# A change to a kernel

A Trainium2 kernel in Tile. Each change is traced through the code before it is run; then its result is given, and at the end why.

## The inputs

From the reference program:

~~~python
D_MODEL = 2048
BATCH = 1
SEQ = 512
DEPTH = 1
DEC_BATCH = 1
DEC_SEQ = 64
PAST_LEN = 512
CHUNK = 64
N_HEADS = 8
HEAD_DIM = 128
ATTN_W = N_HEADS * HEAD_DIM
CONV_GROUPS = 8
CONV_CH = D_MODEL - ATTN_W
CONV_WIDTH = 3
IN_COLS = 3 * ATTN_W + 3 * CONV_CH
D_FF = ((8 * D_MODEL + 3 * 256 - 1) // (3 * 256)) * 256
QBLOCK = 128
EPS = 1e-6
kernel_name = "stick_breaking_shortconv_hybrid_stream_step"
_drawn_inputs = setup_inputs
def setup_inputs(seed: int = 0) -> dict:
    key = jax.random.key(seed)
    ks = jax.random.split(key, 20)
    f32 = jnp.float32
    nrm = lambda k, shape, s: jax.random.normal(k, shape, f32) * s
    return {
        "x_prompt": nrm(ks[0], (BATCH, SEQ, D_MODEL), 1.0),
        "x_sample": nrm(ks[1], (DEC_BATCH, DEC_SEQ, D_MODEL), 1.0),
        "cache_k": nrm(ks[2], (DEPTH, DEC_BATCH, PAST_LEN, N_HEADS, HEAD_DIM), 1.0),
        "cache_v": nrm(ks[3], (DEPTH, DEC_BATCH, PAST_LEN, N_HEADS, HEAD_DIM), 1.0),
        "state_conv": nrm(ks[4], (DEPTH, DEC_BATCH, CONV_WIDTH - 1, CONV_CH), 1.0),
        "g_norm1": 1.0 + nrm(ks[5], (DEPTH, D_MODEL), 0.01),
        "w_in": nrm(ks[6], (DEPTH, D_MODEL, IN_COLS), D_MODEL ** -0.5),
        "g_q": 1.0 + nrm(ks[7], (DEPTH, HEAD_DIM), 0.01),
        "g_k": 1.0 + nrm(ks[8], (DEPTH, HEAD_DIM), 0.01),
        "conv_w": nrm(ks[9], (DEPTH, CONV_WIDTH, CONV_CH), CONV_WIDTH ** -0.5),
        "g_attn_out": 1.0 + nrm(ks[10], (DEPTH, ATTN_W), 0.01),
        "g_conv_out": 1.0 + nrm(ks[11], (DEPTH, CONV_CH), 0.01),
        "w_out": nrm(ks[12], (DEPTH, D_MODEL, D_MODEL), D_MODEL ** -0.5),
        "g_norm2": 1.0 + nrm(ks[13], (DEPTH, D_MODEL), 0.01),
        "w_gate": nrm(ks[14], (DEPTH, D_MODEL, D_FF), D_MODEL ** -0.5),
        "w_up": nrm(ks[15], (DEPTH, D_MODEL, D_FF), D_MODEL ** -0.5),
        "w_down": nrm(ks[16], (DEPTH, D_FF, D_MODEL), D_FF ** -0.5),
    }
def setup_inputs(seed=0):
    import zlib
    import numpy as np
    out = dict(_drawn_inputs(seed))
    spreads = {}
    factors = {'g_norm1': 3.739,
     'g_q': 8.0,
     'g_k': 5.404,
     'g_attn_out': 47.129,
     'g_conv_out': 43.536,
     'g_norm2': 31.593,
     'state_conv': 3.977}
    for name, (base, spread) in spreads.items():
        noise = np.random.default_rng([zlib.crc32(name.encode()), seed]).standard_normal(out[name].shape)
        drawn = base * np.exp(spread * noise) if base else spread * noise
        out[name] = __import__('jax').numpy.asarray(drawn.astype(out[name].dtype))
    for name, factor in factors.items():
        out[name] = (out[name] * factor).astype(out[name].dtype)
    return out
~~~

## The kernel

This version passes the check below. Parts that the changes do not touch are left out, as marked.

~~~python
import heapq
import math
from contextlib import ExitStack
import concourse.bass as bass
import concourse.tile as tile
from concourse import mybir
from concourse.masks import make_identity
from concourse._compat import with_exitstack
F32 = mybir.dt.float32
F32R = mybir.dt.float32r
AF = mybir.ActivationFunctionType
ALU = mybir.AluOpType
PSUM = bass.MemoryType.PSUM
P = 128
TP = 512
TS = 64
T = TP + TS
HALF = T // 2
HALVES = ((0, HALF), (HALF, T))
BK = 32
D = 2048
KD = D // P
NH = 8
AW = NH * P
NG = 8
CW = NG * P
FF = 5632
NFF = FF // P
CH = 4
EPS = 1e-6
NEG = -1.0e30
QB = TP // P
NP = KD // 2
NFP = NFF // 2
DC = D // 256
SLOTS = 7
FORMS = 7
DOWN = (
# ... lines 39 to 44 left out
HEADS_A = (
# ... lines 46 to 49 left out
NA = len(HEADS_A)
def down_calls():
    done, calls, gone = [0] * DC, [], 0
    for d, a, b in DOWN:
        assert done[d] == a and b <= gone + SLOTS
        done[d] = b
        calls.append([p + SLOTS for p in range(gone, min(done)) if p + SLOTS < NFP])
        gone = min(done)
    assert gone == NFP
    return calls
class Pipeline:
    def __init__(self):
        self.now, self.seq, self.heap = 0, 0, []
    def spawn(self, gen, delay=0):
        self.seq += 1
        heapq.heappush(self.heap, (self.now + delay, self.seq, gen))
    def run_due(self):
        while self.heap and self.heap[0][0] <= self.now:
            gen = heapq.heappop(self.heap)[2]
            try:
                self.spawn(gen, next(gen))
            except StopIteration:
                pass
    def tick(self):
        self.now += 1
        self.run_due()
    def flush(self):
        while self.heap:
            self.now = max(self.now, self.heap[0][0])
            self.run_due()
# ... lines 80 to 86 left out
):
# ... lines 88 to 92 left out
    yp, ys = y_prompt[0], y_sample[0]
# ... lines 94 to 96 left out
    const = ctx.enter_context(tc.tile_pool(name="const", bufs=1, side="left"))
    wpool = ctx.enter_context(tc.tile_pool(name="wpool", bufs=2, side="left"))
    rpool = ctx.enter_context(tc.tile_pool(name="rpool", bufs=1, side="left"))
    tmp = tc.alloc_tile_pool(name="tmpa", bufs=2, side="left")
    rpad = ctx.enter_context(tc.tile_pool(name="rpad", bufs=1, side="right"))
    rpad.tile([P, 56], F32, name="rpad_t")
    ypool = tc.alloc_tile_pool(name="ypool", bufs=1, reuse_waits="tile", side="right")
    tpool = tc.alloc_tile_pool(name="tpool", bufs=1, reuse_waits="tile", side="right")
    xpool = tc.alloc_tile_pool(name="xpool", bufs=1, side="right")
    lpool = tc.alloc_tile_pool(name="lpool", bufs=1, reuse_waits="tile", side="left")
# ... lines 107 to 112 left out
    ps_pj = ctx.enter_context(tc.tile_pool(name="ps_pj", bufs=3, space=PSUM))
    ps_z = tc.alloc_tile_pool(name="ps_z", bufs=1, space=PSUM)
    def misc(name):
        return ps_z.tile([P, 512], F32, tag="misc", name=name, bufs=2)
# ... lines 117 to 121 left out
    UNITS = {n - NA: (kind, i, 0, NP) for n, (kind, i) in enumerate(HEADS_A)}
    gu = [(kind, fp, 0, NP) for fp in range(NFP) for kind in ("gate", "up")]
    NGU = len(gu)
    calls = down_calls()
    gu += [("down", d, a, b - a) for d, a, b in DOWN]
    NU = len(gu)
# ... lines 128 to 130 left out
    raw_tile = {"A": wpool.tile([P, 2, 2048], F32, tag="raw", name="raw_a", bufs=1)}
    def weight_raw(i):
        src, nk, ncol = specs[i]
        raw = raw_tile["A"][:, i % 2, : nk * ncol]
        return raw, raw.rearrange("p (k c) -> p k c", k=nk), src
    def weight_split(i):
        nk, ncol = specs[i][1:]
        hi = wpool.tile([P, 2048], F32R, tag="whi", name=f"whi{i}")[:, : nk * ncol]
        lo = wpool.tile([P, 2048], F32R, tag="wlo", name=f"wlo{i}")[:, : nk * ncol]
        ready.append((hi.rearrange("p (k c) -> p k c", k=nk), lo.rearrange("p (k c) -> p k c", k=nk)))
        return hi, lo
    def weight_parts(raw, hi, lo, a, b, lo_eng):
        nc.scalar.copy(out=hi[:, a:b], in_=raw[:, a:b])
        lo_eng.tensor_tensor(out=lo[:, a:b], in0=raw[:, a:b], in1=hi[:, a:b].bitcast(F32), op=ALU.subtract)
    raws = {}
    def load_weight():
        i = len(raws)
        raws[i], raw3, src = weight_raw(i)
        nc.sync.dma_start(out=raw3, in_=src)
    def split_weight(lo_eng):
        raw = raws[len(ready)]
        n = specs[len(ready)][1] * specs[len(ready)][2]
        hi, lo = weight_split(len(ready))
        for a in range(0, n, 1024):
            weight_parts(raw, hi, lo, a, a + 1024, lo_eng)
# ... lines 156 to 160 left out
        def pieces_of(j):
            hi, lo = weight_split(j)
            for a in range(0, 2048, 512):
                weight_parts(raws[j][:, :2048], hi, lo, a, a + 512, nc.vector)
                yield 7
# ... lines 166 to 178 left out
    def product(ps, whi, wlo, csl, frame, nk, a, b):
        for k in range(nk):
            xhi, xlo = frame(k)
            for n, (w_, x_) in enumerate(((whi, xhi), (wlo, xhi), (whi, xlo))):
                mm(ps, w_[:, k, csl], x_[:, a:b], start=(k == 0 and n == 0), stop=(k == nk - 1 and n == 2))
            pipe.tick()
    def split(hi, lo, src, lo_eng=None):
        cast = nc.scalar.copy(out=hi, in_=src)
        (lo_eng or nc.vector).tensor_tensor(out=lo, in0=src, in1=hi.bitcast(F32), op=ALU.subtract)
        return cast.ins
    def parts(name, bufs=2):
        t = tmp.tile([P, 2, HALF], F32R, tag="hl", name=name, bufs=bufs)
        return t[:, 0], t[:, 1]
    ident = const.tile([P, P], F32, name="ident")
    make_identity(nc, ident)
    oner = const.tile([P, P], F32R, name="oner")
    nc.vector.tensor_scalar(out=oner, in0=ident, scalar1=0.0, scalar2=1.0, op0=ALU.mult, op1=ALU.add)
    rows = {}
    def load_vectors():
        r0 = 0
        for name, ap, n in (("gq", g_q[0], 1), ("gk", g_k[0], 1),
                            ("ga", g_attn_out[0], NH), ("gc", g_conv_out[0], NG),
                            ("cw", conv_w[0].rearrange("w d -> (w d)"), 3 * NG),
                            ("st", state_conv[0, 0].rearrange("w d -> (w d)"), 2 * NG), ("g2", g_norm2[0], KD)):
            rows[name] = r0
            nc.sync.dma_start(out=vraw[r0 : r0 + n, :], in_=ap.rearrange("(r c) -> r c", c=P))
            r0 += n
    g1c = const.tile([P, KD], F32, name="g1c")
    vec = const.tile([P, P], F32, name="vec")
    gqs = const.tile([P, 1], F32, name="gqs")
    def turn_vectors(ps):
        nc.tensor.transpose(ps[:, :P], vraw, ident)
        nc.vector.tensor_copy(vec, ps[:, :P])
        nc.vector.tensor_scalar(out=gqs, in0=vec[:, rows["gq"] : rows["gq"] + 1], scalar1=1.0 / math.sqrt(P),
                                scalar2=None, op0=ALU.mult)
    epsc = const.tile([P, 1], F32, name="epsc")
    nc.vector.memset(epsc, EPS)
    def col(name, i=0):
        return vec[:, rows[name] + i : rows[name] + i + 1]
    def rsqrt_mean(dst, src, n, width):
        ms = tmp.tile([P, HALF], F32, tag="ms", name="ms", bufs=1)[:, :width]
        y = tmp.tile([P, HALF], F32, tag="acc", name="y", bufs=1)[:, :width]
        t = tmp.tile([P, HALF], F32, tag="t", name="t", bufs=1)[:, :width]
        nc.vector.tensor_scalar(out=ms, in0=src, scalar1=1.0 / n, scalar2=EPS, op0=ALU.mult, op1=ALU.add)
        nc.scalar.activation(out=y, in_=ms, func=AF.Ln)
        nc.scalar.activation(out=y, in_=y, func=AF.Exp, scale=-0.5)
        nc.vector.tensor_tensor(out=t, in0=y, in1=y, op=ALU.mult)
        nc.vector.scalar_tensor_tensor(out=t, in0=t, scalar=-0.5, in1=ms, op0=ALU.mult, op1=ALU.mult)
        nc.vector.scalar_tensor_tensor(out=dst, in0=t, scalar=1.5, in1=y, op0=ALU.add, op1=ALU.mult)
    def channel_sums(src_hi, src_lo, a, b, name):
        ps = misc(name)[:, : b - a]
        mm(ps, oner, src_hi, start=True, stop=False)
        mm(ps, oner, src_lo, start=False, stop=True)
        return ps
# ... lines 233 to 235 left out
    def room(n, c):
        if c is not None:
            return [h for h in free if h == ("AB"[c], n % 2)]
        if UNITS[n][3] <= 4:
            lone = [h for h in free if (h[0], 1 - h[1]) not in free]
            return (lone or free)[-1:]
        both = [[(t, 0), (t, 1)] for t in "AB" if (t, 0) in free and (t, 1) in free]
        return both[0] if both else []
    hold = []
    def source(n, c):
        kind, i, a, m = UNITS[n]
        if n >= 0:
            w = {"gate": w_gate, "up": w_up, "down": w_down}[kind]
            c0 = 2 * i * P + (c or 0) * P
        else:
            w, c0 = w_in, {"qk": c * AW + i * P, "v": 2 * AW + (2 * i + c) * P, "gb": 3 * AW + (2 * i + c) * P,
                           "gh": 3 * AW + (1 + c) * CW + i * P}[kind]
        wide_ = P if c is not None else 2 * P
        return w[2 * a * P : 2 * (a + m) * P, c0 : c0 + wide_].rearrange("(k p) c -> p k c", p=P), wide_, m
# ... lines 255 to 276 left out
    def weight_sums(n):
        st, m, tt = unit[n], UNITS[n][3], nc.vector.tensor_tensor
        st["a21"], st["a22"] = (region[n, 1][0][:, :, q, :] for q in range(2))
        st["s1"] = spool[0].tile([P, NP, P], F32, tag="s1", name="s1")[:, :m]
# ... lines 281 to 291 left out
    def prepare(n, p_):
# ... lines 293 to 302 left out
        src = {1: "a11", 2: "a12", 3: "a12", 4: "a22", 5: "s1", 6: "a11", 7: "a21"}[p_]
        slot_turn[0] += 1
        whl = wpool.tile([P, 2, NP, P], F32R, tag=("whi", "wlo")[slot_turn[0] % 2], name="whl")[:, :, :m]
# ... lines 306 to 325 left out
    def one_sum(n):
        st = unit[n]
        if "sums" not in st:
            st["sums"] = weight_sums(n)
        st["summed"] = next(st["sums"]) or 0
    def multiply(ps, n, p_, start):
        whl, xs_ = operand.pop((n, p_)), frames(n, p_)
        for j, (xh, xl) in enumerate(xs_):
            for q, (w_, x_) in enumerate(((0, xh), (1, xh), (0, xl))):
                mm(ps, whl[:, w_, j, :], x_, start=(start and j == 0 and q == 0),
                   stop=(j == len(xs_) - 1 and q == 2), skip_group_check=True)
            pipe.tick()
    def frames(n, p_):
        kind, _, a, m = UNITS[n]
        if n < 0:
            return [a_frame(p_, j) for j in range(NP)]
        if kind == "down":
            return [(slots[a + j][p_ - 1][:, 0, :], slots[a + j][p_ - 1][:, 1, :]) for j in range(m)]
        if p_ < 3:
            return h2a[p_ - 1 :: 2]
        if p_ == 3:
            return b22s
        return [(frame_sum(p_, j, 0), frame_sum(p_, j, 1)) for j in range(m)]
    def run(n, p_, early=False):
        st = unit[n]
        kind, fp = UNITS[n][:2]
        def kept(tag):
            t = tmp.tile([P, HALF], F32, tag=tag, name="part", bufs=1)
            nc.scalar.copy(out=t, in_=st["y"])
            return t
        def done(c, i, ps, part=None):
            if n < 0:
                a_finish(n, c, i, ps, part)
            elif kind != "down":
                finish(kind, fp, c, i, ps, part)
            elif n in last:
                store_y(n, c, i)
# ... lines 363 to 378 left out
        if p_ == 1:
            st["y"] = ps_pj.tile([P, HALF], F32, tag="pj", name="psy")
            multiply(st["y"], n, 1, True)
            st["p1"] = kept("ms")
        elif p_ == 2:
            x = ps_z.tile([P, 512], F32, tag="z0", name="psx2")[:, :HALF]
            multiply(x, n, 2, True)
            if n == 0:
                def later_done():
                    yield 6
                    done(0, 0, x, st["p1"])
# ... lines 390 to 398 left out
        elif p_ == 7:
            st["w"] = ps_z.tile([P, 512], F32, tag=f"z{n % 2 + 1}", name="psw")[:, :HALF]
# ... lines 401 to 413 left out
        elif p_ == 3 and early:
            st["v"] = ps_pj.tile([P, HALF], F32, tag="pj", name="psv")
# ... lines 416 to 426 left out
    b11 = xpool.tile([P, NP, 2, HALF], F32R, name="b11")
    bod = xpool.tile([P, NP, 2, 2, HALF], F32R, name="bod")
    b12a = lpool.tile([P, NP - 1, 2, HALF], F32R, tag="rb", name="b12a")
    b12b = lpool.tile([P, 2, HALF], F32R, tag="s1", name="b12b")
    vecs = lpool.tile([P, T + 4], F32, tag="u", name="vecs")
# ... lines 432 to 435 left out
    UW = T + 4
    def a_frame(p_, j):
        if p_ == 1:
            t = b11[:, j]
        elif p_ in (2, 3):
            t = bod[:, j, p_ - 2]
        elif p_ in (5, 6):
            t = t12a[j][:, p_ - 5]
        else:
            t = t34a[j][:, {7: 0, 4: 1}[p_]]
        return t[:, 0, :], t[:, 1, :]
    R1 = None
    XCH = ((0, 1), (1, 2)) + tuple((k, k + 2) for k in range(2, KD, 2))
    xin, xsn = {}, {}
    def load_x(c):
        k0, k1 = XCH[c]
        j, o = k0 // 2, k0 % 2 * 4 * P
        if o == 0:
            xin[f"t{j}"] = tpool.tile([P, 8 * P], F32, tag=f"t{j}", name=f"xin{j}")
        xin[c] = xin[f"t{j}"][:, o : o + 4 * (k1 - k0) * P].rearrange("p (i c) -> p i c", i=4)
        nc.sync.dma_start(out=xin[c], in_=xp[:, k0 * P : k1 * P].rearrange("(i p) c -> p i c", p=P))
    def load_s(c, queue=nc.sync):
        t = tmp.tile([P, 2, HALF], F32, tag="hl", name="xsn", bufs=3).rearrange("p i t -> p (i t)")
        xsn[c] = t[:TS, : 4 * P]
        queue.dma_start(out=xsn[c], in_=xs[:, 4 * c * P : 4 * (c + 1) * P])
    stp = {}
    banks = {}
    def turn_x(kt, low=None):
# ... lines 464 to 466 left out
        psx = ps_z.tile([P, 512], F32, tag=f"z{kt % 2}", name=f"psx{kt}")
# ... lines 468 to 480 left out
        if q == 0:
            stp[j] = ypool.tile([P, 2, T], F32, tag=f"y{j}", name=f"st{j}")
# ... lines 483 to 498 left out
    def x_sums(j, tag):
# ... lines 500 to 502 left out
        b11s = tmp.tile([P, HALF], F32, tag="ms", name="b11s", bufs=1)
        b22s = tmp.tile([P, HALF], F32, tag="t", name="b22s", bufs=1)
        nc.scalar.activation(out=b11s, in_=ev[:, :HALF], func=AF.Copy, scale=ge)
        nc.scalar.activation(out=b22s, in_=od[:, HALF:], func=AF.Copy, scale=go)
        ta, tb = (tmp.tile([P, 2, HALF], F32, tag=tag, name="tab", bufs=3 if tag == "hl" else 2) for _ in range(2))
# ... lines 508 to 514 left out
    def x_parts(j):
        ta, tb = tabs.pop(j)
        two = t12a[j] = tpool.tile([P, 2, 2, HALF], F32R, tag=f"t{j}", name=f"t12a_{j}")
        split(two[:, :, 0, :], two[:, :, 1, :], ta)
        t34a[j] = ypool.tile([P, 2, 2, HALF], F32R, tag=f"y{j}", name=f"t34a_{j}")
        split(t34a[j][:, :, 0, :], t34a[j][:, :, 1, :], tb)
    def square(src, acc, eng):
        if eng is nc.vector:
            eng.scalar_tensor_tensor(out=src, in0=src, scalar=1.0, in1=src, op0=ALU.mult, op1=ALU.mult, accum_out=acc)
        else:
            eng.activation(out=src, in_=src, func=AF.Square, accum_out=acc)
    def x_squares(j):
        for c in ((0, 1) if j == 0 else (j + 1,)):
            for i in range(4):
                square(xin[c][:, i, :], ssx[:, i, c : c + 1], nc.vector if i == 3 else nc.scalar)
    def store_x(j):
        nc.sync.dma_start(out=xt_dram[2 * j : 2 * j + 2].rearrange("k p t -> p k t"), in_=stp[j])
    def e_tile(name):
        return tmp.tile([P, 2, HALF], F32, tag="e", name=name).rearrange("p i t -> p (i t)")
    def hl_tile(name):
        return tmp.tile([P, 2, HALF], F32, tag="hl", name=name, bufs=3).rearrange("p i t -> p (i t)")
    LAG = 3
    with tc.manual_schedule(engines={mybir.EngineType.Activation, mybir.EngineType.DVE, mybir.EngineType.SP}):
        wv = {}
        def raw0(q):
            return raw_tile["A"][:, q // 2, q % 2 * 1024 : (q % 2 + 1) * 1024]
        def load_wv(v, q, a=0, b=4):
            c0 = 2 * AW + 2 * v * P
            nc.sync.dma_start(out=raw0(q).rearrange("p (k c) -> p k c", k=4)[:, a:b],
                              in_=w_in[(4 * q + a) * P : (4 * q + b) * P, c0 : c0 + 2 * P]
                              .rearrange("(k p) c -> p k c", p=P))
        def split_wv(v, q, a=0, b=4):
            if q % 2 == 0 and a == 0:
                wv[v, q // 2] = [wpool.tile([P, 2048], F32R, tag=tag, name=tag) for tag in ("whi", "wlo")]
            a, b = 256 * a, 256 * b
            hi, lo = (t[:, q % 2 * 1024 : (q % 2 + 1) * 1024][:, a:b] for t in wv[v, q // 2])
            if v == q == a == 0:
                nc.vector.tensor_copy(hi, raw0(q)[:, a:b])
                return lambda: nc.vector.tensor_tensor(out=lo, in0=raw0(q)[:, a:b], in1=hi.bitcast(F32), op=ALU.subtract)
            split(hi, lo, raw0(q)[:, a:b])
# ... lines 555 to 578 left out
        v0ps = [[ps_pj.tile([P, HALF], F32, tag="pj", name="pj") if (c, i) != (1, 1) else
                 ps_z.tile([P, 512], F32, tag="z2", name="pjz")[:, :HALF] for i in range(2)] for c in range(2)]
        def step0(v, banks_, kt):
            for c in range(2):
                for i in range(2):
                    if kt % 2:
                        t = bod[:, kt // 2, i]
                    else:
                        t = b11[:, kt // 2] if i == 0 else b12a[:, kt // 2] if kt < KD - 2 else b12b
                    for n, (w_, x_) in enumerate(((0, 0), (1, 0), (0, 1))):
                        w3 = wv[v, kt // 8][w_].rearrange("p (k c) -> p k c", k=8)
                        mm(banks_[c][i], w3[:, kt % 8, c * P : (c + 1) * P], t[:, x_, :], start=(kt == 0 and n == 0),
                           stop=(kt == KD - 1 and n == 2))
# ... lines 592 to 630 left out
        v1ps = [[(ps_z.tile([P, 512], F32, tag=f"z{c + 1}", name="pjz") if c == i else misc("pjm"))[:, :HALF]
                 for i in range(2)] for c in range(2)]
        load_columns([("A", 0)])
        R1 = rpool.tile([P, T], F32, tag="R", name="R1", bufs=2)
        def row_pieces():
            return [(i * P, P if i < 4 else TS) for i in range(5)]
# ... lines 637 to 660 left out
    e1 = [lpool.tile([P, UW - 2], F32, tag=f"c{c}", name="E1")[:, :T] for c in range(2)]
# ... lines 662 to 664 left out
    def first_scale():
        yield 5
        psr, psv = (ps_z.tile([P, 512], F32, tag=tag, name=name) for tag, name in (("z1", "ps_r1"), ("z2", "ps_vec")))
# ... lines 668 to 678 left out
    def plain_tokens(E, h, lag):
        yield lag
        pa = misc("tok_p")
        for i in range(4):
            nc.tensor.transpose(pa[:, i * P : (i + 1) * P], E[:, i * P : (i + 1) * P], ident)
        t = hl_tile("tokp")[:, :TP].rearrange("p (i d) -> p i d", d=P)
        for i in range(4):
# ... lines 686 to 689 left out
        pb = misc("tok_q")
        nc.tensor.transpose(pb[:TS, :P], E[:, TP:T], ident)
        tz = hl_tile("toks")[:TS, :P]
        nc.scalar.activation(out=tz, in_=pb[:TS, :P], func=AF.Copy, scale=rst[:TS, 4:5])
        nc.sync.dma_start(out=vs[:, h, :], in_=tz)
        nc.sync.dma_start(out=v_dram[h][TP:], in_=tz)
    def tokens(E, dst, dst_s, dram, lag):
        yield lag
        t = hl_tile("tok")
        nc.vector.transpose(out=t, in_=E)
        for g in range(0, P, BK):
            rows = t[g : g + BK].rearrange("j (t c) -> j t c", c=BK)
            for b, to in ((TP, dst), (T, dram)):
                if to is not None:
                    nc.sync.dma_start(out=to[:, g : g + BK].rearrange("(t j) c -> j t c", j=BK),
                                      in_=rows[:, : b // BK])
        for a in range(TP, T, BK):
            nc.sync.dma_start(out=dst_s[a - TP : a - TP + BK].rearrange("j (g c) -> g j c", c=BK), in_=t[:, a : a + BK])
    def last_tokens(E, dst, dst_s, dram, lag):
        yield lag
        pa = misc("tok_a")
        for i in range(4):
            nc.tensor.transpose(pa[:, i * P : (i + 1) * P], E[:, i * P : (i + 1) * P], ident)
        ta = hl_tile("tok")[:, :TP]
        nc.scalar.copy(out=ta, in_=pa)
# ... lines 715 to 719 left out
        pb = misc("tok_b")
        nc.tensor.transpose(pb[:, :P], E[:, T - P : T], ident)
        tb = hl_tile("tokz")[:, :P]
        nc.scalar.copy(out=tb, in_=pb[:, :P])
# ... lines 724 to 728 left out
    cstate = rpool.tile([P, 2, 2, NG], F32, name="cstate")
    def pieces(a, b):
        return ((a, min(b, TP), 0),) + (((TP, b, 2),) if b > TP else ())
    def normed(n, h, c, a, b, s2, E):
        yield 12 if n == -2 else 24 if n == 4 - NA else 20
# ... lines 734 to 749 left out
    def group_scale(acc_, bufs):
        for a, b in HALVES:
            ss = misc("ssg")[:, :HALF]
            mm(ss, oner.bitcast(F32), acc_[:, a:b], start=True, stop=True)
            yt = tmp.tile([P, 2, HALF], F32, tag="hl", name="ytg", bufs=bufs)
# ... lines 755 to 762 left out
    def a_finish(n, c, i, ps, part):
        if UNITS[n][0] == "gb" and c == i == 0:
            def later():
                yield 12
                a_done(n, c, i, ps, part)
            pipe.spawn(later())
        else:
            a_done(n, c, i, ps, part)
    def a_done(n, c, i, ps, part):
        kind, g = UNITS[n][:2]
        a, b = HALVES[i]
        if kind in ("v", "qk"):
            if (n, c) not in etile:
                etile[n, c] = (lpool.tile([P, UW - 2], F32, tag=f"c{n + 2}", name="E2")[:, :T]
                               if n > -3 and c == 0 else e_tile(f"E{n}"))
            E = etile[n, c]
# ... lines 779 to 783 left out
            if kind == "qk":
                sq = hl_tile("sq")[:, :HALF] if c == i == 1 else bank
                s2 = tmp.tile([P, 2, HALF], F32R, tag="hl", name="s2", bufs=3)
# ... lines 787 to 796 left out
        if kind == "gh":
            if g not in ctile:
                ctile[g] = lpool.tile([P, UW - 2], F32, tag=f"c{g % 2}", name="c")
            cg = ctile[g]
            seen[n, i] = seen.get((n, i), 0) + 1
            if seen[n, i] == 1:
                nc.vector.tensor_tensor(out=cg[:, a:b], in0=ps, in1=part, op=ALU.add)
                nc.vector.tensor_tensor(out=cg[:, a:b], in0=cg[:, a:b], in1=R1[:, a:b], op=ALU.mult)
                nc.gpsimd.tensor_tensor(out=cg[:, a:b], in0=cg[:, a:b], in1=R1[:, a:b], op=ALU.mult)
                return
            if g not in utile:
                utile[g] = lpool.tile([P, UW], F32, tag="u", name="u")
                nc.gpsimd.memset(utile[g][:, 0:2], 0.0)
                for r in range(2):
                    nc.gpsimd.tensor_copy(utile[g][:, TP + 2 + r : TP + 3 + r], col("st", r * NG + g))
            u = utile[g]
            if part is not None:
# ... lines 814 to 821 left out
            if seen[n] == 2:
                nc.gpsimd.tensor_copy(cstate[:, 0, :, g], u[:, TP : TP + 2])
                nc.gpsimd.tensor_copy(cstate[:, 1, :, g], u[:, UW - 2 : UW])
                nc.scalar.activation(out=cg, in_=u[:, 0 : UW - 2], func=AF.Copy, scale=col("cw", g))
                for r in (1, 2):
                    nc.vector.scalar_tensor_tensor(out=cg, in0=u[:, r : UW - 2 + r], scalar=col("cw", r * NG + g),
                                                   in1=cg, op0=ALU.mult, op1=ALU.add)
                for p0, p1, o in pieces(0, T):
                    nc.gpsimd.tensor_tensor(out=cg[:, p0 + o : p1 + o], in0=cg[:, p0 + o : p1 + o], in1=R1[:, p0:p1],
                                            op=ALU.mult)
            return
# ... lines 833 to 835 left out
        m = tmp.tile([P, 2, HALF], F32R, tag="hl", name="mc", bufs=3)
        src = ps
# ... lines 838 to 843 left out
        if not accc:
            accc.append(rpool.tile([P, T], F32, tag="R", name="accc", bufs=2))
# ... lines 846 to 848 left out
        else:
            nc.scalar.activation(out=sq, in_=o_, func=AF.Square)
            nc.gpsimd.tensor_tensor(out=accc[0][:, a:b], in0=accc[0][:, a:b], in1=sq, op=ALU.add)
        nc.scalar.activation(out=m[:, 0], in_=o_, func=AF.Copy, scale=col("gc", g))
        nc.vector.scalar_tensor_tensor(out=m[:, 1], in0=o_, scalar=col("gc", g), in1=m[:, 0].bitcast(F32),
# ... lines 854 to 858 left out
    raw_tile["B"] = lpool.tile([P, 2, 2048], F32, tag="rb", name="raw_b")
# ... lines 860 to 869 left out
    def mixed_conv(k):
        return mixc[:, k, 0, :], mixc[:, k, 1, :]
    for k_ in range(2, 4):
        prepare(*order[k_])
    for k_, (n, p_) in enumerate(order):
# ... lines 875 to 881 left out
        if (n, p_) == (-1, 3):
            xpool.release()
            cpool = tc.alloc_tile_pool(name="cpool", bufs=1, reuse_waits="tile", side="right")
            mixc = cpool.tile([P, NG, 2, T], F32R, name="mixc")
# ... lines 886 to 889 left out
        if (n, p_) == (-1, 7):
            first = next_weight(), ps_pj.tile([P, HALF], F32, tag="pj", name="pjo")
# ... lines 892 to 894 left out
    bpool = tc.alloc_tile_pool(name="bpool", bufs=1, reuse_waits="tile", side="left")
    qf, kf = (bpool.tile([P, T], F32, name=name) for name in ("qf", "kf"))
    qh, ql, kh, kl = (bpool.tile([P, TP], F32R, name=name) for name in ("qh", "ql", "kh", "kl"))
    cK = bpool.tile([P, 4, P], F32, name="cK")
    ws = bpool.tile([P, 320], F32, name="ws")
    kcT = bpool.tile([P, TP], F32, name="kcT")
    neg1r, trir = (bpool.tile([P, P], F32R, name=name) for name in ("neg1r", "trir"))
    m01, mneg = (bpool.tile([P, P], F32, name=name) for name in ("m01", "mneg"))
    s01, sneg = (bpool.tile([P, TS], F32, name=name) for name in ("s01", "sneg"))
    cV = bpool.tile([P, 4, P], F32, name="cV")
    vtok = bpool.tile([P, 5, P], F32, name="vtok")
    sph, spl = (bpool.tile([P, T], F32R, name=name) for name in ("sph", "spl"))
    pr0, pr2 = (bpool.tile([P, n], F32, name=name) for name, n in (("pr0", TP), ("pr2", 384)))
    ph0, pl0 = (bpool.tile([P, TP], F32R, name=name) for name in ("ph0", "pl0"))
    ph1, pl1, s0h, s0l = (bpool.tile([P, 384], F32R, name=name) for name in ("ph1", "pl1", "s0h", "s0l"))
    vz = bpool.tile([P, 2, P], F32R, name="vz")
    def load_qk(h):
        nc.sync.dma_start(out=qf, in_=qk_dram[h, 0])
        nc.sync.dma_start(out=kf, in_=qk_dram[h, 1])
    def split_qk():
        split(qh, ql, qf[:, :TP])
        split(kh, kl, kf[:, :TP])
    def load_cached_keys(h):
        nc.sync.dma_start(out=cK, in_=ck[:, h, :].rearrange("(i p) d -> p i d", p=P))
    def fetch_v(h):
        first = nc.sync.dma_start(out=vtok[:, 4], in_=v_dram[h][T - P :])
        with tc.issue_after(first.ins):
            nc.sync.dma_start(out=vtok[:, :4], in_=v_dram[h][:TP].rearrange("(i p) d -> p i d", p=P))
        nc.sync.dma_start(out=cV, in_=cv[:, h, :].rearrange("(i p) d -> p i d", p=P))
# ... lines 924 to 926 left out
    fetch_v(0)
    nc.vector.tensor_scalar(out=neg1r, in0=ident, scalar1=0.0, scalar2=-1.0, op0=ALU.mult, op1=ALU.add)
    onef = oner.bitcast(F32)
    neg1f = neg1r.bitcast(F32)
    nc.gpsimd.affine_select(out=m01, in_=neg1f, compare_op=ALU.is_ge, fill=0.0, base=0,
                            pattern=[[-1, P]], channel_multiplier=1)
    nc.vector.tensor_copy(trir, m01)
    trif = trir.bitcast(F32)
    nc.gpsimd.affine_select(out=m01, in_=onef, compare_op=ALU.is_ge, fill=0.0, base=-1,
                            pattern=[[1, P]], channel_multiplier=-1)
    nc.vector.tensor_scalar(out=mneg, in0=m01, scalar1=-NEG, scalar2=NEG, op0=ALU.mult, op1=ALU.add)
    nc.gpsimd.affine_select(out=s01, in_=onef[:, :TS], compare_op=ALU.is_ge, fill=0.0, base=TS - 1,
                            pattern=[[1, TS]], channel_multiplier=-1)
    nc.gpsimd.memset(s01[:TS, :], 0.0)
    nc.vector.tensor_scalar(out=sneg, in0=s01, scalar1=-NEG, scalar2=NEG, op0=ALU.mult, op1=ALU.add)
    x2t = []
    PLAIN = 4
    def load_x2():
        j = len(x2t)
        if j < NP:
            x2t.append(ypool.tile([P, 2, T], F32, tag=f"y{j}", name=f"x2_{j}"))
            if j >= PLAIN:
                nc.sync.dma_start(out=x2t[j], in_=xt_dram[2 * j : 2 * j + 2].rearrange("k p t -> p k t"))
# ... lines 950 to 952 left out
    for h in range(NH):
        t = tpool.tile([P, 2, T], F32R, tag=f"t{h}", name=f"mixa{h}")
        mixa.append((t[:, 0, :], t[:, 1, :]))
    def x2(kt):
        return x2t[kt // 2][:, kt % 2, :]
    def out_proj(frame, R, after=None, before=None, first=None):
        for c in range(D // 256):
# ... lines 960 to 963 left out
            for j in range(2):
                kt = 2 * c + j
                for a, b in HALVES:
                    if first and kt == a == 0:
                        ps = first[1]
                    else:
                        ps = ps_pj.tile([P, HALF], F32, tag="pj", name="pjo")
# ... lines 971 to 974 left out
                    def finish_out(wait, ps=ps, kt=kt, a=a, b=b):
                        yield wait
                        nc.vector.tensor_tensor(out=ps, in0=ps, in1=R[:, a:b], op=ALU.mult)
                        nc.vector.tensor_tensor(out=x2(kt)[:, a:b], in0=ps, in1=x2(kt)[:, a:b], op=ALU.add)
                    pipe.spawn(finish_out(3 if after and kt == a == 0 else 0))
                    pipe.run_due()
                if first and j and c < PLAIN:
                    nc.gpsimd.dma_start(out=x2t[c], in_=xt_dram[2 * c : 2 * c + 2].rearrange("k p t -> p k t"),
                                        accum_op=ALU.add)
                if after:
                    after(kt)
    def state_out():
        yield 9
        pst = misc("ps_state")
        nc.tensor.transpose(pst[:32, :P], cstate.rearrange("p a r g -> p (a r g)"), ident)
        cst = rpool.tile([32, P], F32, name="cst")
        nc.scalar.copy(out=cst, in_=pst[:32, :P])
        nc.sync.dma_start(out=conv_prompt[0, 0].rearrange("r (g c) -> (r g) c", c=P), in_=cst[:16, :])
        nc.sync.dma_start(out=conv_sample[0, 0].rearrange("r (g c) -> (r g) c", c=P), in_=cst[16:, :])
    def softplus(dst, ps, scratch):
        nc.scalar.activation(out=scratch, in_=ps, func=AF.Abs)
        nc.scalar.activation(out=scratch, in_=scratch, func=AF.Exp, scale=-1.0)
        nc.scalar.activation(out=scratch, in_=scratch, func=AF.Ln, bias=1.0)
        nc.vector.scalar_tensor_tensor(out=dst, in0=ps, scalar=0.0, in1=scratch, op0=ALU.max, op1=ALU.add)
    kw = dict(start=False, skip_group_check=True)
    bt = {}
    def open_b():
        bt["accA"] = rpool.tile([P, T], F32, tag="R", name="accA", bufs=2)
        hl = [tmp.tile([P, 2, HALF], dt, tag="hl", name="hbl", bufs=3).rearrange("p i t -> p (i t)") for dt in (F32, F32, F32R)]
        e_, v_ = (tmp.tile([P, 2, HALF], F32R, tag="e", name="hbe").rearrange("p i t -> p (i t)")[:, :512] for _ in range(2))
        bt["pr"], bt["sp"] = [pr0, hl[0][:, :384], pr2], hl[1]
        bt["s1h"], bt["s1l"] = (hl[2][:, q * 256 : (q + 1) * 256] for q in range(2))
        bt["ph"], bt["pl"] = [ph0, ph1, e_[:, :256]], [pl0, pl1, e_[:, 256:]]
        v_ = v_.rearrange("p (f i d) -> p f i d", f=2, d=P)
        bt["vh"], bt["vl"] = ([v_[:, f, 0], v_[:, f, 1], vz[:, f]] for f in range(2))
        bt["v2"] = v_
    def split_v():
        split(bt["v2"][:, 0], bt["v2"][:, 1], vtok[:, 0:2, :])
        split(bt["vh"][2], bt["vl"][2], vtok[:, 2, :])
    def keys_cached(h):
        kc = ps_pj.tile([P, 512], F32, tag="pj", name="kc")
        for i in range(4):
            nc.tensor.transpose(kc[:, i * P : (i + 1) * P], cK[:, i, :], ident)
        nc.scalar.copy(out=kcT, in_=kc)
        if h + 1 < NH:
            load_cached_keys(h + 1)
    width = (512, 384, 256)
    full = (512, 384, 384)
    def attend(h):
# ... lines 1024 to 1026 left out
        def scores(i):
            kk, q0 = slice(i * P, (i + 1) * P), i * P
            if i == 3:
                mm(zb[i], kf[:, kk], qf[:, q0:TP], stop=False, **kw)
                return
            for n, (a_, b_) in enumerate(((kh, qh), (kl, qh), (kh, ql))):
                mm(zb[i], a_[:, kk], b_[:, q0:TP], start=(n == 0), stop=False, skip_group_check=True)
        for b in (2, 1, 0):
            z[b] = ps_z.tile([P, 512], F32, tag=f"z{b}", name=f"z{b}")
# ... lines 1036 to 1043 left out
            for i in blocks:
                nc.gpsimd.tensor_tensor(out=pb[i][:, :P], in0=pb[i][:, :P], in1=m01, op=ALU.mult)
            split(ph[b], pl[b], pr[b][:, : width[b]])
            if b == 2:
                nc.gpsimd.tensor_tensor(out=pb[2][:, P:], in0=pb[2][:, P:], in1=pb[3], op=ALU.add)
                split(s1h, s1l, pb[2])
            if b == 1:
                nc.gpsimd.tensor_tensor(out=pb[1][:, P:], in0=pb[1][:, P:], in1=pb[2], op=ALU.add)
                split(s0h, s0l, pb[1])
            yield 3 if b else 1
# ... lines 1054 to 1061 left out
        softplus(sp[:, :320], zs[:, :320], sp[:, :320])
        nc.gpsimd.tensor_tensor(out=sp[:, 256:320], in0=sp[:, 256:320], in1=s01, op=ALU.mult)
        sums = sp[:, 320:]
        nc.gpsimd.tensor_copy(sums[:, 192:256], sp[:, 256:320])
        for b in (2, 1, 0):
            nc.gpsimd.tensor_tensor(out=sums[:, b * TS : (b + 1) * TS], in0=sums[:, (b + 1) * TS : (b + 2) * TS],
                                    in1=sp[:, (b + 1) * TS : (b + 2) * TS], op=ALU.add)
        yield 8
        if h == 0:
            split_v()
        def sample_weights():
            mm(zs[:, :320], trir, sph[:, :320], stop=False, **kw)
            mm(zs[:, :320], trir, spl[:, :320], stop=False, **kw)
            mm(zs[:, :256], neg1r, sph[:, 320:], stop=False, **kw)
            mm(zs[:, :256], neg1r, spl[:, 320:], stop=True, **kw)
            nc.vector.scalar_tensor_tensor(out=zs[:, 256:320], in0=zs[:, 256:320], scalar=0.0, in1=sneg,
                                           op0=ALU.min, op1=ALU.add)
            nc.scalar.activation(out=ws, in_=zs[:, :320], func=AF.Exp)
        def weights(b):
            for i in ((2, 3) if b == 2 else (b,)):
                nc.vector.scalar_tensor_tensor(out=zb[i][:, :P], in0=zb[i][:, :P], scalar=0.0, in1=mneg,
                                               op0=ALU.min, op1=ALU.add)
            nc.scalar.activation(out=pr[b][:, : full[b]], in_=z[b][:, : full[b]], func=AF.Exp)
            return split(ph[b], pl[b], pr[b][:, : width[b]])
# ... lines 1086 to 1113 left out
        sq = [tmp.tile([P, HALF], F32, tag=tag, name="sqa", bufs=1) for tag in ("ms", "t")]
        def squares(q):
            a, b = HALVES[q]
            if h == 0:
                nc.gpsimd.tensor_copy(accA[:, a:b], sq[q])
            else:
                eng = nc.vector if h == NH - 1 else nc.gpsimd
                eng.tensor_tensor(out=accA[:, a:b], in0=accA[:, a:b], in1=sq[q], op=ALU.add)
        def mixed(ps, a, b):
            nc.scalar.activation(out=hi[:, a:b], in_=ps, func=AF.Copy, scale=ga)
            nc.vector.scalar_tensor_tensor(out=lo[:, a:b], in0=ps, scalar=ga, in1=hi[:, a:b].bitcast(F32),
                                           op0=ALU.mult, op1=ALU.subtract)
        yield 2
        vh, vl = bt["vh"], bt["vl"]
        po = ps_pj.tile([P, 512], F32, tag="pj", name="po")
        mm(po[:, 384:512], vtok[:, 3, :], pb[3], start=True, stop=False, skip_group_check=True)
        for i in (2, 1, 0):
            for n, (a_, b_) in enumerate(((vh, ph), (vl, ph), (vh, pl))):
                mm(po[:, i * P : 512], a_[i], b_[i][:, : 512 - i * P], stop=(i == 0 and n == 2), **kw)
            if i == 2:
                yield 3
                sample_weights()
            elif i == 1:
                yield 3
        mixed(po, 0, TP)
        nc.scalar.activation(out=sq[0], in_=po[:, :HALF], func=AF.Square)
        squares(0)
        nc.scalar.activation(out=sq[1][:, : TP - HALF], in_=po[:, HALF:], func=AF.Square)
        yield 1
        os_ = zs[:, 384 : 384 + TS]
# ... lines 1144 to 1152 left out
    PERIOD = 29
    def heads():
        yield 9
        open_b()
        yield 3
        for h in range(NH):
            pipe.spawn(attend(h))
            yield PERIOD
# ... lines 1161 to 1168 left out
    tmp = tc.alloc_tile_pool(name="tmp", bufs=2, reuse_waits="tile", side="left")
    lpad = tc.alloc_tile_pool(name="lpad", bufs=1, side="left")
    lpad.tile([P, 64], F32, name="lpad_t")
    pipe.spawn(group_scale(accA, 2), 9)
    h2pool = tc.alloc_tile_pool(name="h2pool", bufs=1, reuse_waits="tile", side="left")
    SB = 2 * FORMS
    h2s = [h2pool.tile([P, n * SB, HALF], F32R, tag=f"s{n}", name=f"h2_s{n}") for n in (2, 1)]
    h2z = h2pool.tile([P, 3 * KD - 3 * SB, HALF], F32R, tag="z", name="h2_z")
# ... lines 1177 to 1180 left out
    w2pool = tc.alloc_tile_pool(name="w2pool", bufs=1, reuse_waits="tile", side="left")
    spool[0] = w2pool
    raw_tile["B"] = w2pool.tile([P, 2, 2048], F32, name="raw_b")
    w2pool.tile([P, NP, P], F32, tag="s1", name="s1_0")
    apool = tc.alloc_tile_pool(name="apool", bufs=1, reuse_waits="tile", side="left")
    acc2 = [apool.tile([P, HALF], F32, name=f"acc2_{i}") for i in range(2)]
    wanted += [(0, 1), (1, 1), (0, 0), (1, 0)] + [(n, c) for n in range(2, NGU) for c in range(2)]
    wanted += [(n, None) for n in range(NGU, NU)]
    down = {}
    t12_dram = tc.dram_tile([2, NP - 1, P, 2, HALF], F32, name="t12_dram")
    t34 = []
    def frame_sums(j):
        ev, od = x2(2 * j), x2(2 * j + 1)
        ge, go = col("g2", 2 * j), col("g2", 2 * j + 1)
        b11 = tmp.tile([P, HALF], F32, tag="ms", name="b11", bufs=1)
        b22 = tmp.tile([P, HALF], F32, tag="t", name="b22", bufs=1)
        nc.scalar.activation(out=b11, in_=ev[:, :HALF], func=AF.Copy, scale=ge)
        nc.scalar.activation(out=b22, in_=od[:, HALF:], func=AF.Copy, scale=go)
        t1, t2 = (tmp.tile([P, HALF], F32, tag="y", name="ta") for _ in range(2))
        t3, t4 = (tmp.tile([P, HALF], F32, tag="r", name="tb") for _ in range(2))
        nc.vector.scalar_tensor_tensor(out=t1, in0=ev[:, HALF:], scalar=ge, in1=b11, op0=ALU.mult, op1=ALU.subtract)
        z = j == NP - 1
        (nc.vector if z else nc.gpsimd).tensor_tensor(out=t2, in0=b22, in1=t1, op=ALU.subtract)
        nc.vector.scalar_tensor_tensor(out=t3, in0=ev[:, HALF:], scalar=ge, in1=b22, op0=ALU.mult, op1=ALU.subtract)
        yield 4
        nc.vector.scalar_tensor_tensor(out=t4, in0=od[:, :HALF], scalar=go, in1=t2, op0=ALU.mult, op1=ALU.subtract)
        for q, t in enumerate((t1, t2)):
            form = down["t12z"][:, q] if z else tmp.tile([P, 2, HALF], F32R, tag="hl", name="t12f")
# ... lines 1209 to 1212 left out
        t34.append(ypool.tile([P, 2, 2, HALF], F32R, tag=f"y{j}", name=f"t34_{j}"))
        for q, t in enumerate((t3, t4)):
            split(t34[j][:, q, 0], t34[j][:, q, 1], t)
    def after_b2(kt):
        for i, (a, b) in enumerate(HALVES):
# ... lines 1218 to 1225 left out
            else:
                sq = tmp.tile([P, HALF], F32, tag="sq", name="sq2")
                nc.scalar.activation(out=sq, in_=src, func=AF.Square)
                nc.gpsimd.tensor_tensor(out=acc2[i], in0=acc2[i], in1=sq, op=ALU.add)
        if kt % 2:
            nc.sync.dma_start(out=x2_dram[kt - 1 : kt + 1].rearrange("k p t -> p k t"), in_=x2t[kt // 2])
# ... lines 1232 to 1237 left out
    def before_b2(c):
        if c == 3:
            load_columns([("B", 0), ("B", 1)])
        elif c == D // 256 - 2:
            load_columns([("A", 0)])
        elif c == D // 256 - 1:
            load_columns([("A", 1)])
    out_proj(lambda k: mixa[k], accA, after_b2, before_b2)
    R2 = rpool.tile([P, T], F32, tag="R", name="R2", bufs=2)
    def row_scale2():
        yield 19
        for i, (a, b) in enumerate(HALVES):
            ss = misc("ss2")[:, :HALF]
            mm(ss, oner.bitcast(F32), acc2[i], start=True, stop=True)
            y, t = (tmp.tile([P, HALF], F32, tag=tag, name="y2") for tag in ("y", "r"))
# ... lines 1253 to 1261 left out
    tpool = tc.alloc_tile_pool(name="tpool", bufs=1, reuse_waits="tile", side="right")
    t12 = tpool.tile([P, 2, NP - 1, 2, HALF], F32R, name="t12")
    t12z = down["t12z"] = tpool.tile([P, 2, 2, HALF], F32R, tag="t12z", name="t12z")
    def load_t12():
        yield 3
        for q in (1, 0):
            nc.sync.dma_start(out=t12[:, q].bitcast(F32), in_=t12_dram[q].rearrange("j p f t -> p j f t"))
            yield 6
    pipe.spawn(load_t12())
    def frame_sum(p_, j, f):
        q = {5: 0, 6: 1, 7: 0, 4: 1}[p_]
        return t34[j][:, q, f, :] if p_ in (7, 4) else t12[:, q, j, f, :] if j < NP - 1 else t12z[:, q, f, :]
    gates = {}
    hid = {}
    def put_form(fp, n, src):
        t = tmp.tile([P, 2, HALF], F32R, tag="hl", name="form")
        split(t[:, 0], t[:, 1], src)
        q = nc.gpsimd if fp == NFP - 1 else nc.sync
        q.dma_start(out=hid_dram[fp][2 * n - 2 : 2 * n].rearrange("f p t -> p f t"), in_=t.bitcast(F32))
    def put_forms(fp, c, i):
        h = hid[fp]
        def both(a, b, out, op=ALU.subtract):
            (nc.vector if fp else nc.gpsimd).tensor_tensor(out=out, in0=a, in1=b, op=op)
        if (c, i) != (0, 1):
            put_form(fp, {(0, 0): 1, (1, 0): 2, (1, 1): 3}[c, i], h[c, i])
# ... lines 1287 to 1315 left out
    def finish(kind, fp, c, i, ps, part=None):
        a, b = HALVES[i]
        if kind == "gate":
            s = gates[c, i] = tmp.tile([P, HALF], F32, tag="r" if i else "y", name="gs")
        else:
            s = tmp.tile([P, HALF], F32, tag="sq", name="ut") if c == i else h2pool.tile([P, HALF], F32, tag="hx", name="ux", bufs=2)
# ... lines 1322 to 1340 left out
    early = {0, 1}
    for n in range(2, NU):
        if n == NGU - 2:
            order += [(n + 1, 1), (n + 1, 2), (n, 3), (n + 1, 6), (n + 1, 7), (n + 1, 5), (n, 4)]
            continue
        if n == NGU - 1:
            order += [(n, 3), (n, 4), (n + 1, 1), (n + 1, 2), (n + 1, 6), (n + 1, 7), (n + 1, 5)]
            continue
        if n + 1 < NU:
            order.append((n + 1, 1))
        order += [(n, 3), (n, 4)] if n + 1 < NU else [(n, 4), (n, 3)]
        if n + 1 < NU:
            order += [(n + 1, p_) for p_ in (2, 6, 7, 5)]
    visits = {d: [n for n in range(NGU, NU) if UNITS[n][1] == d] for d in range(DC)}
    first, last = {v[0] for v in visits.values()}, {v[-1] for v in visits.values()}
    residual = {}
# ... lines 1357 to 1360 left out
    def take_blocks(d):
# ... lines 1362 to 1367 left out
        elif d < 3:
            t = down["t"] if d == 1 else ypool.tile([P, 4, HALF], F32, tag=f"y{NP - 1}", name=f"acc{d}")
            four = [t[:, q, :] for q in range(4)]
        elif d < 6:
            four = [pool.tile([P, HALF], F32, tag=tag, name=f"acc{d}", bufs=2)
                    for pool, tag in (((tmp, "y"), (tmp, "r")) if d == 4 else ((tmp, "sq"), (h2pool, "hx")))
                    for _ in range(2)]
        else:
            pool, tag = (tmp, "hl") if d == 6 else (rpool, "R")
            two = [pool.tile([P, 2, HALF], F32, tag=tag, name=f"acc{d}", bufs=2) for _ in range(2)]
            four = [t[:, q, :] for t in two for q in range(2)]
        for q, ap in enumerate(four):
            acc[d, q // 2, q % 2] = ap
    def open_blocks():
        for name, pool, n, tag in (("z", h2pool, 6, "z"), ("t", tpool, 4, "t12z"), ("ax", down["pool"], 2, "ax")):
            down[name] = pool.tile([P, n, HALF], F32, tag=tag, name=f"acc_{name}")
    def add_residual(d):
        for c in range(2):
            for i, (a, b) in enumerate(HALVES):
                nc.gpsimd.dma_start(out=acc[d, c, i], in_=x2_dram[2 * d + c][:, a:b], accum_op=ALU.add)
    def load_pair(p):
        q = p % SLOTS
# ... lines 1390 to 1402 left out
    def store_blocks(n, c, i):
        d = UNITS[n][1]
        src, c0, f0 = acc[d, c, i], (2 * d + c) * P, HALVES[i][0]
        n_p = min(HALF, TP - f0)
        def work():
            yield 9
            if not spare:
                spare.extend(down["pool"].tile([P, HALF], F32, tag=f"ob{k}", name="ob") for k in range(2))
            ob = spare.pop(0)
            nc.vector.transpose(out=ob, in_=src)
            spare.append(src)
            yield 5
            for k in range(P // BK):
                rows = ob[k * BK : (k + 1) * BK, :n_p].rearrange("j (t c) -> j t c", c=BK)
                cg = slice(c0 + k * BK, c0 + (k + 1) * BK)
                nc.sync.dma_start(out=yp[f0 : f0 + n_p, cg].rearrange("(t j) c -> j t c", j=BK), in_=rows)
            for a in range(n_p, HALF, BK):
                nc.sync.dma_start(out=ys[a - n_p : a - n_p + BK, c0 : c0 + P].rearrange("j (g c) -> g j c", c=BK),
                                  in_=ob[:, a : a + BK])
        pipe.spawn(work())
    rests = []
    def store_y(n, c, i):
        if n < NU - 1:
            store_blocks(n, c, i)
            return
        d = UNITS[n][1]
        src, cs, f0 = acc[d, c, i], slice((2 * d + c) * P, (2 * d + c + 1) * P), HALVES[i][0]
        r = HALF - 2 * P
        def put(f, ap, queue=nc.sync):
            rows, n_p = ap.shape[0], max(min(TP - f, ap.shape[0]), 0)
            if n_p:
                queue.dma_start(out=yp[f : f + n_p, cs], in_=ap[:n_p])
            if n_p < rows:
                queue.dma_start(out=ys[f + n_p - TP : f + rows - TP, cs], in_=ap[n_p:])
        def work():
            yield 3 if i < c else 6
            po = misc("pot")[:, : 3 * P]
            for q in range(3):
                w = min(P, HALF - q * P)
                nc.tensor.transpose(po[:w, q * P : (q + 1) * P], src[:, q * P : q * P + w], ident)
            yield 1
            ob = src[:, : 2 * P].rearrange("p (i c) -> p i c", c=P)
            nc.scalar.copy(out=ob, in_=po[:, : 2 * P].rearrange("p (i c) -> p i c", c=P))
            if len(rests) % 2 == 0:
                rests.append(spare.pop(0))
            else:
                rests.append(rests[-1])
            obs = rests[-1][:r, : P] if len(rests) % 2 else rests[-1][:r, P : 2 * P]
            nc.scalar.copy(out=obs, in_=po[:r, 2 * P :])
            yield 1
            if i == 0:
                nc.sync.dma_start(out=yp[: 2 * P, cs].rearrange("(i p) c -> p i c", p=P), in_=ob)
            else:
                put(f0, ob[:, 0, :])
                put(f0 + P, ob[:, 1, :])
            put(f0 + 2 * P, obs, nc.gpsimd if n == NU - 1 else nc.sync)
        pipe.spawn(work())
    turned = {(NGU - 1, 2): (0, 1), (NGU - 1, 6): (2, "w"), (NGU - 1, 7): (3, "w"), (NGU - 1, 5): (4,), (NGU - 1, 3): (5,)}
    PACE = 24
# ... lines 1462 to 1464 left out
    AHEAD = 4
    for k_ in range(2, AHEAD):
        prepare(*order[k_])
    for k_, (n, p_) in enumerate(order):
        if (n, p_) == (NGU - 1, 1):
# ... lines 1470 to 1472 left out
            down["pool"] = tc.alloc_tile_pool(name="dpool", bufs=1, reuse_waits="tile", side="left")
# ... lines 1474 to 1508 left out
_INS = ["x_prompt", "x_sample", "cache_k", "cache_v", "state_conv", "g_norm1", "w_in", "g_q", "g_k", "conv_w",
        "g_attn_out", "g_conv_out", "w_out", "g_norm2", "w_gate", "w_up", "w_down"]
_OUTS = [((1, 512, 2048), "float32"), ((1, 64, 2048), "float32"),
         ((1, 1, 512, 8, 128), "float32"), ((1, 1, 512, 8, 128), "float32"), ((1, 1, 2, 1024), "float32"),
         ((1, 1, 64, 8, 128), "float32"), ((1, 1, 64, 8, 128), "float32"), ((1, 1, 2, 1024), "float32")]
def kernel(**inputs):
# ... lines 1515 to 1521 left out
    for name in _INS:
        a = _np.ascontiguousarray(inputs[name])
        arrays[f"in_{name}_dram"] = a
        args.append(nc.dram_tensor(f"in_{name}_dram", a.shape, _mybir.dt.from_np(a.dtype), kind="ExternalInput").ap())
    for i, (shape, dtype) in enumerate(_OUTS):
        dt = _mybir.dt.from_np(_np.dtype(dtype))
        args.append(nc.dram_tensor(f"out_{i}_dram", shape, dt, kind="ExternalOutput").ap())
# ... lines 1529 to 1533 left out
~~~

## The check

Each version is built for the chip and then run in the instruction-level simulator with its race detector on. The run must end, and the outputs must be finite and agree with the reference within bounds. A version can fail by a data race, a semaphore race, a deadlock, NaN or inf, wrong values, a read of memory that it has not written, or a refusal by the build. The simulator fills memory that was never written with NaN and refuses most reads of bytes that still belong to an earlier tile. Tile gives a tile its slot at its first write; tiles of one tag take their slots in the order in which the code first writes them, while other ready work may be reordered; a deadlock over slots is found when the kernel is built. The race detector takes semaphore waits and drains, with what follows from them, as order. Queue order serves between TensorE's matmuls and transposes, except in the row-tile case below; on another engine it does not order a compute instruction's write after an earlier compute instruction's read, whatever the distance. It also counts as data races, when nothing orders them, two engines on one PSUM bank and 32-partition quadrant, reads included; two matmuls from different row tiles of one tiling mode into one bank and quadrant; and two Pool instructions in which different Q7 cores both read or both write the same 16 partitions, the cores being counted from each operand's start partition. A wait on an engine's compute instruction covers its earlier compute instructions. Most reads of SBUF or PSUM bytes last written under another tensor's name are refused, padding included.

## Change 1, to the kernel above

~~~diff
--- before.py
+++ after.py
@@ -1427,19 +1427,14 @@
             return
         d = UNITS[n][1]
         src, cs, f0 = acc[d, c, i], slice((2 * d + c) * P, (2 * d + c + 1) * P), HALVES[i][0]
-        r = HALF - 2 * P
-        def put(f, ap, queue=nc.sync):
-            rows, n_p = ap.shape[0], max(min(TP - f, ap.shape[0]), 0)
-            if n_p:
-                queue.dma_start(out=yp[f : f + n_p, cs], in_=ap[:n_p])
-            if n_p < rows:
-                queue.dma_start(out=ys[f + n_p - TP : f + rows - TP, cs], in_=ap[n_p:])
+        cuts = (0, P, TP - f0 if i else 2 * P, HALF)
+        r = HALF - cuts[2]
         def work():
             yield 3 if i < c else 6
             po = misc("pot")[:, : 3 * P]
             for q in range(3):
-                w = min(P, HALF - q * P)
-                nc.tensor.transpose(po[:w, q * P : (q + 1) * P], src[:, q * P : q * P + w], ident)
+                w = cuts[q + 1] - cuts[q]
+                nc.tensor.transpose(po[:w, q * P : (q + 1) * P], src[:, cuts[q] : cuts[q + 1]], ident)
             yield 1
             ob = src[:, : 2 * P].rearrange("p (i c) -> p i c", c=P)
             nc.scalar.copy(out=ob, in_=po[:, : 2 * P].rearrange("p (i c) -> p i c", c=P))
@@ -1452,10 +1447,11 @@
             yield 1
             if i == 0:
                 nc.sync.dma_start(out=yp[: 2 * P, cs].rearrange("(i p) c -> p i c", p=P), in_=ob)
+                nc.gpsimd.dma_start(out=yp[2 * P : HALF, cs], in_=obs)
             else:
-                put(f0, ob[:, 0, :])
-                put(f0 + P, ob[:, 1, :])
-            put(f0 + 2 * P, obs, nc.gpsimd if n == NU - 1 else nc.sync)
+                nc.sync.dma_start(out=yp[f0 : f0 + P, cs], in_=ob[:, 0, :])
+                nc.sync.dma_start(out=yp[f0 + P : TP, cs], in_=ob[: TP - f0 - P, 1, :])
+                nc.gpsimd.dma_start(out=ys[:, cs], in_=obs)
         pipe.spawn(work())
     turned = {(NGU - 1, 2): (0, 1), (NGU - 1, 6): (2, "w"), (NGU - 1, 7): (3, "w"), (NGU - 1, 5): (4,), (NGU - 1, 3): (5,)}
     PACE = 24
~~~

### Trace

**Step 1, the hunks.**
- Hunk 1 drops `put` and `r = HALF - 2 * P`. It adds `cuts = (0, P, TP - f0 if i else 2 * P, HALF)` and `r = HALF - cuts[2]`. It touches no tag or pool.
- Hunk 1 also changes the transposes. Width is now `cuts[q + 1] - cuts[q]` and the source is `src[:, cuts[q] : cuts[q + 1]]`. The destination stays `po[:w, q * P : (q + 1) * P]`, in a `misc` PSUM bank.
- Hunk 2 replaces the three `put` calls by explicit stores: for i = 0 a gpsimd store of `obs` to `yp`; for i = 1 two sync stores to `yp` and one gpsimd store to `ys`.
- Between the hunks stand unchanged lines: the copy of `po[:, : 2 * P]` into `ob`, the `rests` choice, and the copy of `po[:r, 2 * P :]` into `obs`, which now uses the new `r`.

**Step 2, the numbers in `cuts`.** HALF = 576 / 2 = 288, TP = 512, and HALVES is ((0, 288), (288, 576)).
- i = 0: f0 = 0, cuts = (0, 128, 256, 288), widths 128, 128, 32, and r = 32. These equal the old `min(P, HALF - q * P)` values of 128, 128, 32 and the old r = 32.
- i = 1: f0 = 288, TP - f0 = 224, cuts = (0, 128, 224, 288), widths 128, 96, 64, and r = 64. The old widths here were 128, 128, 32.

So only i = 1 changes its transposes.

**Step 3, is the i = 1 path reached?** `store_y` returns early when `n < NU - 1`. In `run`, `elif n in last: store_y(n, c, i)` is the caller, and `last` holds `v[-1]` of each `visits` list. NU - 1 is the largest index in the range, so it is the last visit of its d and belongs to `last`. The body of `add` and part of `run` are left out. Still, the output has both halves of each column block, and the line `if i == 0: ... else:` serves both, so i = 1 runs for c = 0 and c = 1.

**Step 4, legality of the new transposes.** For q = 1, i = 1, the input is `src[:, 128:224]`, 128 partitions by 96 columns, and the output is `po[:96, 128:256]`, fp32 in PSUM. For q = 2 the input is `src[:, 224:288]` and the output `po[:64, 256:384]`. The outputs start at partition 0, and 96 and 64 are whole quadrants. The row of `po` is 384 fp32, or 1536 bytes, inside one 2 KiB bank. Shapes and memories agree with `ident` of [P, P]. No refusal follows from these.

**Step 5, which bytes of `po` have a writer?** `misc(name)` returns a new tile of tag `misc`, bufs 2, for each call. For i = 1 the writes into `pot` are:
- q = 0: partitions 0..127, columns 0..127.
- q = 1: partitions 0..95, columns 128..255.
- q = 2: partitions 0..63, columns 256..383.

Partitions 96..127 of columns 128..255 are named by no write. Could the 96-wide transpose fill the fourth quadrant as a side effect? The Trainium skill's PSUM page says a TensorE write touches the quadrants its output covers, here three, and that even on inactive partitions of a written quadrant only the status bit is set and the data stays. The gap of 32 partitions by 512 bytes therefore keeps whatever the bank held.

**Step 6, who reads that gap?** After `yield 1` the unchanged line runs: `nc.scalar.copy(out=ob, in_=po[:, : 2 * P].rearrange("p (i c) -> p i c", c=P))`. It has no partition bound, so it reads all 128 partitions of columns 0..255. That includes partitions 96..127 of columns 128..255.

Is there a writer of those bytes under this tile's name before the read? The three transposes are the only writes to `po` in `work`, and each `work` makes its own `pot`. The two `misc` slots have been used by earlier tiles, among them `ss2` (all 128 partitions, columns 0..287, from the `oner` matmul) and earlier `pot` tiles. The bytes in the gap thus belong to an earlier `misc` tile or were never written. Both are refused reads by the rules of the check. Before the change q = 1 had width 128, so the same copy was covered; the narrower transpose took that cover away.

**Step 7, does it matter that the rows are not stored?** The store is `ob[: TP - f0 - P, 1, :]`, which is `ob[:96, 1, :]`, so the stale values in ob partitions 96..127 never reach an output. On values alone the result would be right. The check, however, judges the read by ScalarE itself, not only what is stored, so the discard does not close the question.

**Step 8, the other read of `po`.** `nc.scalar.copy(out=obs, in_=po[:r, 2 * P :])` reads partitions 0..63, columns 256..383 for i = 1, and 0..31 for i = 0. The q = 2 transposes write exactly these. Covered.

**Step 9, `obs` and `rests`.** `rests[-1][:r, : P]` or `[:r, P : 2 * P]` picks one of two 128-column halves of a [P, HALF] tile from `spare`. Two users of one tile take disjoint columns 0..127 and 128..255, and r = 64 stays within 128 partitions. Each `obs` is fully written by the ScalarE copy before its DMA, and Tile supplies that wait.

**Step 10, the stores.**
- i = 0: `yp[:256]` from `ob`, then `yp[256:288, cs]` with 32 rows from `obs`. Agrees.
- i = 1: `yp[288:416]` with 128 rows, `yp[416:512]` with 96 rows from `ob[:96, 1, :]`, and `ys[:, cs]` with 64 rows from `obs`. Tokens 512..575 are src columns 224..287, which is the q = 2 transpose. Agrees.

The DRAM ranges of the stores are disjoint, so no two of them race.

**Step 11, weighing.** One fault stands: the unbounded ScalarE copy of `pot` for i = 1 reads 32 partitions that no transpose of this tile writes. It holds on every schedule, since no order of the printed instructions fills those bytes. Shapes, bounds, stored values and store order close. The run is expected to stop at that copy, in the final output stage, with a refused read of memory not written under this tile's name.

Verdict before the run: it reads memory that it has not written, or goes out of bounds (chance of passing: 4 in 100).

### Result

The version read memory that it had not written, or went out of bounds.

~~~text
RuntimeError: Attempt to read data for psum tensor pot_26053 (id: 510) accessed memory that's potentially conflicting with
  - ss2_10199 (line 116, id: 266)
~~~

## Trying a fix

Step 6 found it: pot_26053 (id 510) is the second-half `pot`, read by the unbounded copy into `ob`; ss2_10199 (id 266, line 116) is the earlier `misc` tile still owning the 32-partition gap. The copy must take only the partitions each transpose wrote.

~~~diff
--- before.py
+++ after.py
@@ -1438,5 +1438,7 @@
             yield 1
             ob = src[:, : 2 * P].rearrange("p (i c) -> p i c", c=P)
-            nc.scalar.copy(out=ob, in_=po[:, : 2 * P].rearrange("p (i c) -> p i c", c=P))
+            for q in range(2):
+                w = cuts[q + 1] - cuts[q]
+                nc.scalar.copy(out=ob[:w, q, :], in_=po[:w, q * P : (q + 1) * P])
             if len(rests) % 2 == 0:
                 rests.append(spare.pop(0))
~~~

Each copy now reads exactly the block its transpose wrote: 128 and 128 rows for i = 0, 128 and 96 for i = 1. The stores read only those rows of `ob`. No tile or space is added, only one ScalarE copy per call, ordered by the same tracked dependencies. The 64-row `obs` copy and stores were never reached before, but their shapes and ranges agree, so a hidden second fault is unlikely. Chance of passing: 94 in 100.

The patched version passed the check.

The patched version passed, so the bounded copies and the 64-row `obs` path both satisfy the check; it was not run on a chip. It gives up the single copy for two and keeps the whole change. "The copy must take only" is too strong, since writing the gap before the copy would also close it.

## Why change 1 failed

The deciding rule is the check's: most reads of bytes last written under another tensor's name are refused, this ScalarE copy's among them, whether or not the values are used later. Before the change the first two transposes were 128 wide in both halves, so all that the copy into `ob` read had a writer under the same `pot`.

On a chip (not run) the copy would bring stale finite or arbitrary bits into 32 rows of `ob` that the printed stores skip; outputs would be unharmed, so the checker alone objects.

The trace in hindsight. The forecast before the first run was right. Steps 5 and 6 decided it; step 2's widths 128, 96, 64 recount correctly. Step 6 left two candidates for the old bytes, an earlier tile or none; the message settles it as `ss2`, which step 6 had listed. Step 7's claim that the refusal falls on the read though the values are dropped is borne out. Step 3 rested partly on left-out lines of `run`, and the message naming a `pot` tile fits it.

To carry over. When a change narrows what is written into a tile, in SBUF or PSUM, compare the partitions and columns of every later read of that tile with what is still written under its name, even if the extra bytes are never stored.
